# A change to a kernel

A Trainium2 kernel in raw Bass. Each change is traced through the code before it is run; then its result is given, and at the end why.

## The inputs

From the reference program:

~~~python
D_MODEL = 2048
BATCH = 1
SEQ = 256
DEPTH = 1
D_INNER_A = 3 * D_MODEL // 2
HEAD_DIM_A = 64
N_HEADS_A = D_INNER_A // HEAD_DIM_A
N_GROUPS_A = 8
HEADS_PER_GROUP = N_HEADS_A // N_GROUPS_A
D_STATE_A = 128
CONV_A = 4
CHUNK = 256
CONV_DIM_A = D_INNER_A + 2 * N_GROUPS_A * D_STATE_A
D_S5 = D_MODEL // 2
S5_GROUP = 16
N_GROUPS_S5 = D_S5 // S5_GROUP
S5_STATE = 64
D_FF = 256 * ((8 * D_MODEL // 3 + 255) // 256)
CONV_FFN = 3
EPS = 1e-6
DT_MIN = 1e-3
DT_MAX = 1e-1
EIG_MAX = -1e-4
IN_COLS = D_INNER_A + CONV_DIM_A + N_HEADS_A + D_S5 + 2 * D_MODEL
kernel_name = "hybrid_ssd_s5_gated_convffn"
~~~

The reference program's inputs, by name, type and shape:

~~~text
x: float32 [1, 256, 2048]
norm_mix_w: float32 [1, 2048]
w_in: float32 [1, 2048, 13360]
conv_a_w: float32 [1, 4, 5120]
conv_a_b: float32 [1, 5120]
dt_bias: float32 [1, 48]
a_log: float32 [1, 48]
d_a: float32 [1, 48]
norm_a_w: float32 [1, 3072]
w_proj_a: float32 [1, 3072, 2048]
s5_lam_re: float32 [1, 64, 64]
s5_lam_im: float32 [1, 64, 64]
s5_log_dt: float32 [1, 64]
s5_b_re: float32 [1, 64, 64, 16]
s5_b_im: float32 [1, 64, 64, 16]
s5_c_re: float32 [1, 64, 16, 64]
s5_c_im: float32 [1, 64, 16, 64]
s5_d: float32 [1, 1024]
w_s5_glu: float32 [1, 1024, 4096]
w_out: float32 [1, 2048, 2048]
norm_ffn_w: float32 [1, 2048]
w_up: float32 [1, 2048, 11264]
conv_ffn_w: float32 [1, 3, 11264]
conv_ffn_b: float32 [1, 11264]
w_down: float32 [1, 5632, 2048]
norm_final_w: float32 [2048]
~~~

## The kernel

This version passes the check below. Parts that the changes do not touch are left out, as marked.

~~~python
import math
from contextlib import ExitStack
import numpy as np
import concourse.bass as bass
from concourse import mybir
F32, F32R, I32 = mybir.dt.float32, mybir.dt.float32r, mybir.dt.int32
ALU, ACTF = mybir.AluOpType, mybir.ActivationFunctionType
ds = bass.ds
P = 128
L = 256
D_MODEL, D_INNER, D_S5, D_FF = 2048, 3072, 1024, 5632
HEADS, GROUPS = 48, 8
HPG = HEADS // GROUPS
HALF = HPG // 2
TPG = D_INNER // GROUPS // P
DT = 64 + HEADS
EPS, EIG_MAX = 1e-6, -1e-4
KT = D_MODEL // P
S5T = 32
RING = 4
UNIT = 4 * 256
ML = L + P
PHASES = {"u0": (1, 4, 1), "u": (3, 4, 3), "zx": (24, 4, 4), "bc": (8, 4, 4), "gate": (16, 4, 2),
          "proj": (8, 6, 2), "glu": (16, 2, 2), "out": (8, 4, 2), "up": (44, 4, 2), "down": (8, 11, 4)}
TOKEN_MAJOR = ("gate", "proj", "glu", "up")
MIXED = ("out", "down")
UNIT0, GROUP0, CHUNK0, N_UNITS, N_ALL, N_CHUNKS = {}, {}, {}, 0, 0, 0
for _n, (_g, _q, _b) in PHASES.items():
    UNIT0[_n], GROUP0[_n], CHUNK0[_n] = N_UNITS, N_ALL, N_CHUNKS
    N_UNITS += _g * _q
    if _n in TOKEN_MAJOR:
        N_CHUNKS += _g // 2
    elif _n in MIXED:
        N_CHUNKS += 3
        N_ALL += 2
    else:
        N_ALL += _g
PARM = {}
_at = 0
for _n, _w in (("norm_mix", 16), ("norm_ffn", 16), ("norm_final", 16), ("norm_a", 24), ("d_a", 24),
               ("conv_a_w", 160), ("conv_a_b", 40), ("conv_f_w", 264), ("conv_f_b", 88), ("s5_d", 8)):
# ... lines 42 to 48 stand in the diff
TWO_PI = 6.2831850
class Tally:
    def __init__(self, eng, sem):
        self.eng, self.sem, self.n, self.i, self.per, self.start = eng, sem, 0, None, 0, 0
    def enter(self, i, per, first=0):
        self.i, self.per, self.first, self.start = i, per, first, self.n
    def leave(self, turns):
        assert self.n - self.start == self.per, f"{self.n - self.start} steps in a turn, not {self.per}"
        self.i, self.n = None, self.start + (turns - self.first) * self.per
    def begun(self, ins):
        ins.then_inc(self.sem, 1)
        self.n += 1
    def hold(self, but=0):
        n = self.n - but
        self.eng.wait_ge(self.sem, n if self.i is None else self.i * self.per + (n - self.first * self.per))
    def done(self, ins):
        self.begun(ins)
        self.hold()
def build_program(nc, a, out):
    ctx = ExitStack()
    with ctx:
        base = nc.sbuf_base + -nc.sbuf_base % 64
        room = nc.sbuf_usable_end - base
        K = 1024
        def at(name, shape, dt, off):
            size = 4 * math.prod(shape[1:])
            assert off + size <= room, (name, off, size, room)
# ... lines 76 to 79 left out
        act16 = at("act16", [P, KT, 2 * L], F32R, 48 * K)
        zx = at("zx", [P, 24, 2, L], F32, 80 * K)
        y_hl = at("y_hl", [P, 24, 2 * L], F32R, 80 * K)
        vn = at("vn", [P, KT, L], F32, 80 * K)
        nw = at("nw", [P, KT, 2 * L], F32R, 80 * K)
# ... lines 85 to 90 left out
        xin = at("xin", [P, KT, L], F32, 152 * K)
        ub = at("ub", [P, 8, L], F32, 168 * K)
        h = at("h", [P, KT, L], F32, 168 * K)
# ... lines 94 to 112 left out
        wdt = at("wdt", [P, KT, 64], F32, 64 * K)
# ... lines 114 to 128 left out
        turned_down = at("turned_down", [P, 4, L], F32, 100 * K)
        flat = at("flat", [P, 4, 4, 2, 32], F32, 189 * K - 64)
        cpad4 = at("cpad4", [P, 4, L + 4], F32, 193 * K - 64)
        C = W + 21 * K
        hw = at("hw", [P, 2, L], F32, 189 * K)
        hsum = at("hsum", [P, 2, L], F32, C)
        fsum = at("fsum", [P, 2, 2, L], F32, C)
        tsum = at("tsum", [P, 2, L], F32, C + 2048)
        bst = at("bst", [P, L], F32, C + 2048)
        cpad = at("cpad", [P, 2, L + 4], F32, C + 4096)
        parm = at("parm", [P, N_PARM], F32, C + 6208)
        rs = at("rs", [P, L], F32, C + 8832)
        sq = at("sq", [P, 2, L], F32, 185 * K)
        sqacc = at("sqacc", [P, 2, L], F32, 187 * K)
        rcol = at("rcol", [P, 2, 1], F32, 184 * K)
        ident_end = at("ident_end", [P, P], F32, 184 * K + 64)
        ones = at("ones", [P, P], F32, C + 9856)
        s5k = at("s5k", [P, 2, S5T], F32, C + 10368)
        dtp = at("dtp", [P, 3], F32, C + 10624)
        scr = nc.dram_tensor("decay_rows", (HEADS, ML), F32).ap()
        merged_at = nc.dram_tensor("merged_blocks", (2, 4, 32, 4, 128), F32).ap()
        blocks_at = nc.dram_tensor("up_blocks", (4, 32, 4, 256), F32).ap()
        psum = ctx.enter_context(nc.psum_tensor("psum", [P, 8, 512], F32))
        BU = [psum[:, 4 + r, :].rearrange("p (k n) -> p k n", k=2) for r in range(4)]
        YS5, YS5_LAST = psum[:, 2, 0:L], psum[:, 5, 0:L]
        CB, XP = psum[:, 4, 0:ML], [psum[:, 5, 0:ML], psum[:, 6, 0:ML]]
        YY = [psum[:, 7, 0:L], psum[:, 7, L:2 * L], psum[:, 4, 0:L]]
        NS, WARM = psum[:, 7, 0:L], psum[:, 6, 0:P]
# ... lines 157 to 162 stand in the diff
        x_in, w_in = [[sem(f"{n}{k}") for k in range(4)] for n in ("x_in", "w_in")]
        parm_in, s5_in, h_in, out_done, scr_w = map(sem, ("parm_in", "s5_in", "h_in", "out_done", "scr_w"))
        dec_in = [sem("dec_in0"), sem("dec_in1")]
        hi_ready, lo_ready, unit_used, hsum_ready, sum_ready = map(
            sem, ("hi_ready", "lo_ready", "unit_used", "hsum_ready", "sum_ready"))
        dve_step, act_step, pool_step, const_ready = map(sem, ("dve_step", "act_step", "pool_step", "const_ready"))
        c_in, parm_rest, b0_in, b_in = map(sem, ("c_in", "parm_rest", "b0_in", "b_in"))
        xsq_sum, xwhi_ready, xwlo_ready, hw_ready, hwhi_ready, hwlo_ready = map(
            sem, ("xsq_sum", "xwhi_ready", "xwlo_ready", "hw_ready", "hwhi_ready", "hwlo_ready"))
        xsq_ready, sq_ready, sqacc_ready, ns_ready, rs_ready, v_ready, vhi_ready, vlo_ready = map(
            sem, ("xsq_ready", "sq_ready", "sqacc_ready", "ns_ready", "rs_ready", "v_ready", "vhi_ready", "vlo_ready"))
        dtp_in, dt_in, dt_exp, dt_row, dt_inv = map(
            sem, ("dtp_in", "dt_in", "dt_exp", "dt_row", "dt_inv"))
        wdt_in, wdt_ready, dts_ready, dt_half, dt_sum, dt_scaled = map(
            sem, ("wdt_in", "wdt_ready", "dts_ready", "dt_half", "dt_sum", "dt_scaled"))
        s5_square, s5_inv, s5p_ready, u_ready, iota_ready, angm_ready = map(
            sem, ("s5_square", "s5_inv", "s5p_ready", "u_ready", "iota_ready", "angm_ready"))
        ubs_ready, rot_free, bu_used, modulus_ready, state_ready, state_in = map(
            sem, ("ubs_ready", "rot_free", "bu_used", "modulus_ready", "state_ready", "state_in"))
        th_ready, sincos, bu_ready, ang_ready, tab_ready, x5_ready, y5_ready, cz_ready, y5_out, y5_gelu, y5_hi, y5_lo = map(
            sem, ("th_ready", "sincos", "bu_ready", "ang_ready", "tab_ready", "x5_ready", "y5_ready", "cz_ready",
                  "y5_out", "y5_gelu", "y5_hi", "y5_lo"))
        tap_ready = sem("tap_ready")
        z_done, conv_done, xbc_done, staged, cb_ready, xp_ready, scan_ready, exp_ready, m_ready, y_ready = map(
            sem, ("z_done", "conv_done", "xbc_done", "staged", "cb_ready", "xp_ready", "scan_ready", "exp_ready",
                  "m_ready", "y_ready"))
        half_hi, half_lo = sem("half_hi"), sem("half_lo")
# ... lines 190 to 195 stand in the diff
            sem, ("ga_sig", "gb_sig", "glu_sig", "m_sum", "m_hi", "m_lo", "conv2_done", "silu2_done", "f_sum",
                  "f_hi", "f_lo"))
        up_free, up_turned, cpad4_ready = map(sem, ("up_free", "up_turned", "cpad4_ready"))
        up_written, up_read = map(sem, ("up_written", "up_read"))
        out_free, out_turned, out_added, down_free, down_turned, down_added = map(
            sem, ("out_free", "out_turned", "out_added", "down_free", "down_turned", "down_added"))
        gate_free, proj_free, glu_free, m_turned, m_written, m_read = map(
            sem, ("gate_free", "proj_free", "glu_free", "m_turned", "m_written", "m_read"))
        block = ctx.enter_context(nc.Block())
        def col(name, n):
            return parm[:, ds(n + PARM[name], 1)]
        def group_bank(g):
            if GROUP0["out"] <= g < GROUP0["down"]:
                return 2 + 2 * (g - GROUP0["out"])
            return 2 * (g % 2)
        def sums(g, half):
            b = group_bank(g)
            return psum[:, b:b + 2, half * L:half * L + L]
        def chunk_banks(name, c):
            b = 2 * ((CHUNK0[name] + c) % 2)
            return psum[:, b:b + 2, :]
        def merged(t, c):
            at_c = t % 2 * L
            return gates[:, t // 2 + 4 * c, :, at_c:at_c + L]
        @block.sync
        def _(sp):
            def merged_write(c):
                sp.wait_ge(m_sum, c + 1)
                for q in range(4):
                    sp.dma_start(merged_at[c % 2, :, :, q, :].rearrange("j p x -> p j x"),
                                 flat_m[c % 2][32 * q:32 * q + 32, :, :, :, :].rearrange("p j s t b -> p j (s t b)")
                                 ).then_inc(m_written, 16)
            def merged_fetch(c):
                sp.wait_ge(m_written, 64 * c + 64)
                if c >= 2:
                    sp.wait_ge(m_turned, c - 1)
                sp.dma_start(quad_m[c % 2][:, :, :, :, :].rearrange("p q s t b -> p (q s t b)"),
# ... lines 233 to 241 left out
            def up_write(c):
                sp.wait_ge(up_free, c + 1)
                for q in range(4):
                    sp.dma_start(blocks_at[:, :, q, :].rearrange("j p x -> p j x"),
                                 flat[32 * q:32 * q + 32, :, :, :, :].rearrange("p j s t b -> p j (s t b)")
                                 ).then_inc(up_written, 16)
            def up_fetch(c):
                sp.wait_ge(up_written, c * 64 + 64)
                sp.dma_start(quad[:, :, :, :, :].rearrange("p q s t b -> p (q s t b)"),
                             blocks_at.rearrange("j p q x -> (j p) (q x)")).then_inc(up_read, 16)
            for c in range(4):
                sp.dma_start(xin[:, 4 * c:4 * c + 4, :], a["x"][:, 4 * c:4 * c + 4, :]).then_inc(x_in[c], 16)
                sp.dma_start(raw[:, c, :], a["w_u"][c]).then_inc(w_in[c], 16)
                if c == 1:
                    sp.dma_start(s5in[:, :, :], a["s5_lam"]).then_inc(s5_in, 16)
            for c in range(4):
                sp.dma_start(wdt[:, 4 * c:4 * c + 4, :],
                             a["w_dt"][c].rearrange("p (k n) -> p k n", k=4)[:, :, 0:64]).then_inc(wdt_in, 16)
            sp.wait_ge(const_ready, 2)
            for lo in (0, 64):
                sp.dma_start(dtp[lo:lo + HEADS, 0:2], a["dtp"]).then_inc(dtp_in, 16)
            for name in list(PHASES)[1:]:
                groups, quads, per = PHASES[name]
                if name == "zx":
                    sp.dma_start(parm[:, KT:], a["parm"][:, KT:]).then_inc(parm_rest, 16)
                    sp.dma_start(craw[:, :, :, :], a["s5_c"]).then_inc(c_in, 16)
                if name == "up":
                    w = a["w_up"].rearrange("(c g q) p (h n) -> c q h p g n", g=2, q=quads, h=2)
                    def up_units(i):
                        for j in range(4 * quads):
                            n, c, q, half = UNIT0[name] + j, j // (2 * quads), j % (2 * quads) // 2, j % 2
                            sp.wait_ge(lo_ready, i * (4 * quads) + (n - RING + 1))
                            sp.dma_start(raw[:, n % RING, :].rearrange("p (g n) -> p g n", g=2),
# ... lines 275 to 283 left out
                    with sp.Fori(2, groups // 4) as i:
                        up_units(i)
                    continue
                if name in TOKEN_MAJOR:
                    w = a["w_" + name].rearrange("(c g q) p (h n) -> c q h p g n", g=2, q=quads, h=2)
                    for j in range(groups * quads):
                        n, c, q, half = UNIT0[name] + j, j // (2 * quads), j % (2 * quads) // 2, j % 2
                        sp.wait_ge(lo_ready, n - RING + 1)
                        sp.dma_start(raw[:, n % RING, :].rearrange("p (g n) -> p g n", g=2), w[c, q, half]
# ... lines 293 to 295 left out
                if name in MIXED:
                    w = a["w_" + name].rearrange("(c g q) p (h n) -> c q h p g n", g=2, q=quads, h=2)
                    for j in range(groups * quads):
                        n, c, q, half = UNIT0[name] + j, j // (2 * quads), j % (2 * quads) // 2, j % 2
                        sp.wait_ge(lo_ready, n - RING + 1)
                        if c < 3:
                            sp.dma_start(raw[:, n % RING, :].rearrange("p (g n) -> p g n", g=2), w[c, q, half]
                                         ).then_inc(w_in[n % RING], 16)
                        else:
                            sp.dma_start(raw[:, n % RING, :], a["w_" + name][j]).then_inc(w_in[n % RING], 16)
                        merged_moves(n)
                        if name == "down" and j in (2, 10):
                            up_write(N_UP - 2 + j // 8)
                        if name == "down" and j in (3, 11):
                            up_fetch(N_UP - 2 + j // 8)
                    continue
                with sp.Fori(0, groups // per) as i:
                    for j in range(per * quads):
                        n = UNIT0[name] + j
                        sp.wait_ge(lo_ready, i * (per * quads) + (n - RING + 1))
                        at_j = 4 + j if name == "u" else j
                        sp.dma_start(raw[:, n % RING, :],
                                     a["w_" + name][ds(i * (per * quads) + at_j, 1), :, :]
                                     .rearrange("o p n -> (o p) n")).then_inc(w_in[n % RING], 16)
                        if name == "u" and 2 <= j < 10:
                            if j == 2:
                                sp.wait_ge(const_ready, 3)
                            r, g = (j - 2) // 2, j % 2
                            row = 32 * r + 16 * g
                            sp.dma_start(bz[row:row + 16, :, 64 * g:64 * g + 64],
                                         a["s5_b"][2 * r + g]).then_inc(b0_in, 16)
# ... lines 327 to 333 stand in the diff
            G = nc.gpsimd
            nc.gpsimd.memset(ones[:, :], 1.0).then_inc(const_ready, 1)
            nc.gpsimd.memset(dtp[:, :], 0.0).then_inc(const_ready, 1)
            nc.gpsimd.memset(bz[:, :, :], 0.0).then_inc(const_ready, 1)
            def load_b(blk):
                for r in range(4):
                    for g in range(2):
                        row = 32 * r + 16 * g
                        pool.dma_start(bz[row:row + 16, :, 64 * g:64 * g + 64],
                                       a["s5_b"][ds(blk * 8 + (2 * r + g), 1), :, :, :]
                                       .rearrange("o c k n -> (o c) k n")).then_inc(b_in, 16)
            def load_decay(g, half):
                rows = scr[ds(g * HPG + half * HALF, HALF), :]
                pool.dma_start(dec[half][:, :, :], rows.rearrange("(o h) n -> o h n", o=1).to_broadcast([P, HALF, ML])
                               ).then_inc(dec_in[half], 16)
            nc.gpsimd.memset(cz[:, :, :, :], 0.0).then_inc(const_ready, 1)
            nc.gpsimd.memset(cpad[:, :, :], 0.0).then_inc(const_ready, 1)
            nc.gpsimd.iota(iotai[:, :], pattern=[[1, L]], base=0, channel_multiplier=0).then_inc(const_ready, 1)
            step.done(nc.gpsimd.memset(ident[:, :], 0.0))
            nc.gpsimd.affine_select(out=ident[:, :], in_=ident[:, :], compare_op=ALU.not_equal, fill=1.0, base=0,
                                    pattern=[[-1, P]], channel_multiplier=1).then_inc(const_ready, 1)
            for m, keep in ((mask, ALU.is_gt), (mask_in, ALU.is_ge)):
                step.done(nc.gpsimd.memset(m[:, :], 1.0))
                for off, width in ((0, L), (L, P)):
                    nc.gpsimd.affine_select(out=m[:, off:off + width], in_=m[:, off:off + width], compare_op=keep,
                                            fill=0.0, base=0, pattern=[[1, width]],
                                            channel_multiplier=-1).then_inc(const_ready, 1)
# ... lines 361 to 413 left out
            def fold(blk, n=1):
                at_c = slice(4 * blk, 4 * (blk + n))
                def wide(k):
                    return s5p[:, k:k + 1, at_c].rearrange("p o j -> p j o").to_broadcast([P, 4 * n, 16])
# ... lines 418 to 452 left out
            dt = rs[0:DT, 0:P]
# ... lines 454 to 494 left out
            pool.wait_ge(y5_ready, 8)
            load_decay(0, 1)
            with pool.Fori(0, GROUPS - 1) as i:
                for half in range(2):
                    pool.wait_ge(y_ready, i * 2 + (half + 1))
                    load_decay(i + 1, half)
            pool.wait_ge(unit_used, UNIT0["out"])
            pool.wait_ge(m_read, 128)
            pool.dma_start(h[:, :, :], a["x"]).then_inc(h_in, 16)
            nc.gpsimd.memset(cpad4[:, :, :], 0.0).then_inc(cpad4_ready, 1)
            pool.wait_ge(unit_used, UNIT0["out"] + 4)
            step.done(nc.gpsimd.memset(ident_end[:, :], 0.0))
            nc.gpsimd.affine_select(out=ident_end[:, :], in_=ident_end[:, :], compare_op=ALU.not_equal, fill=1.0,
                                    base=0, pattern=[[-1, P]], channel_multiplier=1).then_inc(ident_ready, 1)
            for n in range(2):
                pool.wait_ge(ns_ready, n + 1)
                if n == 0:
                    pool.wait_ge(glu_free, 8)
                else:
                    pool.wait_ge(up_turned, N_UP)
                nc.gpsimd.memset(sqacc[:, :, :], 0.0).then_inc(sqacc_ready, 1)
                with pool.Fori(0, 8 - n) as i:
                    pool.wait_ge(sqacc_ready, i + (9 * n + 1))
                    pool.wait_ge(sq_ready, i + (8 * n + 1))
                    nc.gpsimd.tensor_tensor(sqacc[:, :, :], sqacc[:, :, :], sq[:, :, :],
                                            ALU.add).then_inc(sqacc_ready, 1)
            pool.wait_ge(sqacc_ready, 17)
            nc.gpsimd.tensor_tensor(sqacc[:, 0, :], sqacc[:, 0, :], sqacc[:, 1, :], ALU.add).then_inc(sqacc_ready, 1)
# ... lines 523 to 528 stand in the diff
            fn = nc.scalar.activation
            def split_hi(n, ahead=0):
                s = n % RING
                act.wait_ge(w_in[s], ahead * (16 // RING) + 16 * (n // RING + 1))
                if n >= RING:
                    act.wait_ge(unit_used, ahead + (n - RING + 1))
                fn(whi[:, s, :], raw[:, s, :], ACTF.Copy).then_inc(hi_ready, 1)
            def take_hsum(g, end, gi=0, ui=0):
                act.wait_ge(unit_used, ui + end)
                if g:
                    act.wait_ge(sum_ready, gi + g)
                fn(hsum[:, :, :], sums(g, 1), ACTF.Copy).then_inc(hsum_ready, 1)
            def root(count, to, nth):
                fn(rs[:, :], NS, ACTF.Ln, bias=EPS, scale=1.0 / count).then_inc(ns_free, 1)
                act.wait_ge(ns_free, nth)
                fn(rs[:, :], rs[:, :], ACTF.Exp, scale=-0.5).then_inc(to, 1)
            def phase(name):
                groups, quads, per = PHASES[name]
                return groups // per, per, quads, UNIT0[name], GROUP0[name]
            def squares(c):
                act.wait_ge(x_in[c], 16)
                fn(xsq[:, c], xin[:, 4 * c:4 * c + 4, :], ACTF.Square).then_inc(xsq_ready, 1)
            def weighed_hi(k):
                fn(nw[:, k, 0:L], xin[:, k, :], ACTF.Identity, scale=col("norm_mix", k)).then_inc(xwhi_ready, 1)
            act.dma_start(parm[:, 0:KT], a["parm"][:, 0:KT]).then_inc(parm_in, 16)
            act.wait_ge(const_ready, 1)
            fn(rs[:, 0:1], ones[:, 0:1], ACTF.Copy)
            act.wait_ge(parm_in, 16)
            for c in range(4):
                act.wait_ge(x_in[c], 16)
                for half, done in ((0, half_hi), (1, hi_ready)):
# ... lines 560 to 563 left out
                    fn(whi[:, c, w], raw[:, c, w], ACTF.Copy).then_inc(done, 1)
# ... lines 565 to 572 left out
            def normed_hi(c):
                act.wait_ge(v_ready, c + 1)
                fn(act16[:, 4 * c:4 * c + 4, 0:L], xin[:, 4 * c:4 * c + 4, :], ACTF.Copy).then_inc(vhi_ready, 1)
            fn(tsum[:, 0, 0:1], ones[:, 0:1], ACTF.Ln)
            act.wait_ge(dts_ready, 1)
            for k in range(2):
                fn(tsum[64 * k:64 * k + 64, 1, 0:P], DTS[64 - 64 * k:128 - 64 * k, k * P:k * P + P], ACTF.Copy
# ... lines 580 to 605 left out
            def sines(k, count):
                act.wait_ge(ang_ready, count)
                step.begun(fn(ang[:, 1, :], ang[:, 0, :], ACTF.Abs))
# ... lines 609 to 611 left out
                fn(tab[k][:, 0:2, :], ang[:, 1:2, :].to_broadcast([P, 2, L]), ACTF.Sin, scale=-TWO_PI,
                   bias=TWO_PI / 4).then_inc(tab_ready, 1)
            def group_tap(name, i, r):
# ... lines 615 to 619 left out
                for t in range(2):
# ... lines 621 to 624 left out
                    ins = fn(to.rearrange("p o n -> p (o n)"), cpad[:, t, 3:3 + L], ACTF.Identity,
                             scale=col("conv_a_w", q * 4 + 3), bias=col("conv_a_b", q))
# ... lines 627 to 666 left out
            fn(ubs[:, :], ub[:, 0, :], ACTF.Copy).then_inc(ubs_ready, 1)
# ... lines 668 to 680 left out
            def group_hi(g):
                act.wait_ge(yv_ready, g + 1)
                fn(y_hl[:, ds(g * TPG, TPG), 0:L], zx[:, ds(g * TPG, TPG), 1, :], ACTF.Copy).then_inc(yhi_ready, 1)
            def gate_turn(i, prev, last=False):
# ... lines 685 to 690 left out
                def stage(g):
                    fn(bst[:, :], bc[:, ds(g, 1), 0, :].rearrange("p o n -> p (o n)"), ACTF.Copy).then_inc(staged, 1)
                    fn(xst[:, :, :], zx[:, ds(g * TPG, TPG), 1, :], ACTF.Copy).then_inc(staged, 1)
# ... lines 694 to 730 left out
                fn(gates[:, i, :, :], chunk_banks("gate", i), ACTF.Copy).then_inc(gate_free, 1)
            for i in range(GROUPS):
                gate_turn(i, i - 1 if i else None, i == GROUPS - 1)
            def proj_turn(c):
                u0 = UNIT0["proj"] + c * 12
                for j in range(12):
# ... lines 737 to 747 left out
                    if c == 0 and j == 8:
                        act.wait_ge(y5_gelu, 1)
                        act.wait_ge(ylo_ready, 8)
                        fn(yb_hl[:, :, 0:L], ub[:, :, :], ACTF.Copy).then_inc(y5_hi, 1)
# ... lines 752 to 760 left out
            def merged_hi(c):
                act.wait_ge(m_turned, c + 1)
                fn(act16[:, 2 * c:2 * c + 2, 0:L], turned_m[c % 2][:, :, :], ACTF.Copy).then_inc(m_hi, 1)
# ... lines 764 to 775 left out
            def weighed_h_hi(g):
                act.wait_ge(hw_ready, g + 1)
                act.nop(nofuse=True)
                fn(nw[:, ds(g * 2, 2), 0:L], hw[:, :, :], ACTF.Copy).then_inc(hwhi_ready, 1)
            QUADRANTS = [(q, j) for q in range(4) for j in range(4)]
            def quadrants(to, name, c, first, last, free):
# ... lines 782 to 784 left out
                for q, j in QUADRANTS[first:last]:
                    ins = fn(to[32 * j:32 * j + 32, :, :, q, :].rearrange("p s t b -> p t s b"),
                             sums_at[32 * q:32 * q + 32, :, :, j, :], ACTF.Copy)
# ... lines 788 to 817 left out
            def take_blocks(c, cc):
# ... lines 819 to 821 left out
                for t in range(2):
                    ins = fn(flat[:, :, :, t, :].rearrange("p j s b -> p s j b"),
                             chunk_banks("up", cc)[:, t, :].rearrange("p (s j b) -> p s j b", s=4, j=4), ACTF.Copy)
# ... lines 825 to 828 left out
            def ff_hi(c, skip):
                act.wait_ge(f_sum, c + 1)
                fn(ff[:, ds(c * 2 + skip, 2), 0:L], fsum[:, :, 0, :], ACTF.Copy).then_inc(f_hi, 1)
# ... lines 832 to 856 left out
            up_pair(5, KT)
            with act.Fori(6, N_UP // 2) as i:
                up_pair(i, KT)
            def up_end(j):
                if j < 8:
                    up_step(j, N_UP - 1, 1, N_UP - 2, KT)
                else:
                    up_step(j - 8, None, 0, N_UP - 1, KT)
            for s in range(88):
                if s < 88 - RING:
                    split_hi(UNIT0["down"] + s + RING)
                if s < 16:
                    up_end(s)
                c, j = s // 22 - 1, s % 22
                if c >= 0 and j < 7:
                    parts = (0, 3, 6, 8, 10, 12, 14, 16)
                    if c and j == 0:
                        act.wait_ge(down_turned, c)
                    quadrants(quad_down, "down", c, parts[j], parts[j + 1], down_free)
                if c >= 0 and j in (9, 10):
                    act.wait_ge(down_added, c + 1)
                    squares_of(2 * c + j - 9, 9 + 2 * c + j - 8)
                if s == 76:
                    take_hsum(GROUP0["down"], UNIT0["down"] + 77)
                    act.wait_ge(sum_ready, GROUP0["down"] + 1)
                    squares_of(6, 16)
            act.wait_ge(sqacc_ready, 17)
            for n, (t, at_t) in enumerate(((0, slice(0, L)), (1, slice(0, P)), (1, slice(P, L)))):
                act.wait_ge(late_h, n + 1)
                fn(sq[:, t, at_t], h[:, KT - 2 + t, at_t], ACTF.Square).then_inc(sq_ready, 1)
                if t == 0:
# ... lines 888 to 897 stand in the diff
            V = nc.vector
            def split_lo(n, ahead=0):
                s = n % RING
                dve.wait_ge(hi_ready, ahead + (n + 1))
                V.tensor_tensor(wlo[:, s, :], raw[:, s, :], whi[:, s, :], ALU.subtract).then_inc(lo_ready, 1)
            def add_halves(to, g, gi=0):
                dve.wait_ge(hsum_ready, gi + (g + 1))
                V.tensor_tensor(to, sums(g, 0), hsum[:, :, :], ALU.add).then_inc(sum_ready, 1)
            def wide_rs(n):
                return rs[:, :].rearrange("p (o n) -> p o n", o=1).to_broadcast([P, n, L])
            def horner(to, x, coefs):
                step.done(V.tensor_scalar(to, x, coefs[0], None, ALU.mult))
                for c in coefs[1:]:
                    step.done(V.scalar_tensor_tensor(to, to, c, x, ALU.add, ALU.mult))
            def mul(to, x, y, op=ALU.mult):
                step.done(V.tensor_tensor(to, x, y, op))
            def weighed_lo(k):
                dve.wait_ge(xwhi_ready, k + 1)
                V.scalar_tensor_tensor(nw[:, k, L:2 * L], xin[:, k, :], col("norm_mix", k), nw[:, k, 0:L],
                                       ALU.mult, ALU.subtract).then_inc(xwlo_ready, 1)
            dve.wait_ge(parm_in, 16)
            for c in range(4):
                for half, ready, done in ((0, half_hi, half_lo), (1, hi_ready, lo_ready)):
                    for k in range(4 * c + 2 * half, 4 * c + 2 * half + 2):
                        weighed_lo(k)
                    dve.wait_ge(ready, c + 1)
                    w = slice(half * 2 * L, half * 2 * L + 2 * L)
                    V.tensor_tensor(wlo[:, c, w], raw[:, c, w], whi[:, c, w], ALU.subtract).then_inc(done, 1)
            dve.wait_ge(wdt_in, 64)
            V.tensor_tensor(wdt[:, :, :], wdt[:, :, :], parm[:, 0:KT].rearrange("p (k o) -> p k o", o=1)
                            .to_broadcast([P, KT, 64]), ALU.mult).then_inc(wdt_ready, 1)
# ... lines 929 to 940 left out
            def dt_inputs():
                dve.wait_ge(rs_ready, 1)
                for k in range(2):
                    rows = slice(64 * k, 64 * k + 64)
                    V.tensor_tensor(tsum[rows, 0, 0:P], tsum[rows, 0, 0:P], rs[rows, k * P:k * P + P], ALU.mult
# ... lines 946 to 955 left out
            def normed(c):
                for k in range(4 * c, 4 * c + 4):
                    ins = V.scalar_tensor_tensor(xin[:, k, :], xin[:, k, :], col("norm_mix", k), rs[:, :],
# ... lines 959 to 1013 left out
            def twice(x):
                return x.rearrange("p (o c) n -> p o (c n)", o=1).to_broadcast([P, 2, 2 * L])
# ... lines 1016 to 1028 left out
            def s5_inputs(count, last):
                dve.wait_ge(bu_used, count)
                ins = V.tensor_tensor(sx[:, :, :], rot[:, 0, :, :], rot[:, 1, ::-1, :], ALU.subtract)
                if last:
                    ins.then_inc(rot_free, 1)
                else:
                    step.begun(ins)
            def s5_scan(tile, last):
# ... lines 1037 to 1039 left out
                m = s5k[:, 1, ds(tile, 1)].to_broadcast([P, L])
                for k in range(2):
                    step.begun(V.tensor_tensor_scan(sx[:, k, :], m, sx[:, k, :], 0.0, ALU.mult, ALU.add))
# ... lines 1043 to 1050 left out
            def conv_pair(to, tile, taps, w, b, ready, tap_done=False, frm=cpad, only=None):
                for k in only or range(taps - (2 if tap_done else 1), -1, -1):
                    off = 3 - (taps - 1) + k
                    for t in range(2):
                        src, q = frm[:, t, off:off + L], tile + t
                        if k == taps - 1:
                            ins = V.tensor_scalar(to[t], src, col(w, q * taps + k), col(b, q), ALU.mult, ALU.add)
                        else:
                            if not (tap_done and k == taps - 2):
                                step.hold(but=1)
                            ins = V.scalar_tensor_tensor(to[t], src, col(w, q * taps + k), to[t], ALU.mult, ALU.add)
                        if k or not t:
                            step.begun(ins)
                if k == 0:
                    ins.then_inc(ready, 1)
            def s5_out(blk, sums_at):
                dve.wait_ge(y5_ready, blk + 1)
                to = ub[:, ds(blk, 1), :].rearrange("p o n -> p (o n)")
                V.scalar_tensor_tensor(to, to, col("s5_d", blk), sums_at, ALU.mult, ALU.add).then_inc(y5_out, 1)
# ... lines 1070 to 1140 left out
            def group_norm(g):
                dve.wait_ge(yrs_ready, g + 1)
                for k in range(TPG):
                    x = zx[:, ds(g * TPG + k, 1), 1, :].rearrange("p o n -> p (o n)")
                    ins = V.scalar_tensor_tensor(x, x, col("norm_a", g * TPG + k), rs[:, :], ALU.mult, ALU.mult)
# ... lines 1146 to 1151 left out
            def gate_turn(i, prev, first_scan=False, next_scan=True):
# ... lines 1153 to 1161 left out
                def blocks(half):
                    dve.wait_ge(exp_ready, i * 2 + (half + 1))
                    V.tensor_tensor(dec[half][:, :, :], dec[half][:, :, :],
                                    cbm[:, :].rearrange("p (o n) -> p o n", o=1).to_broadcast([P, HALF, ML]),
                                    ALU.mult).then_inc(m_ready, 1)
                def tokens():
# ... lines 1168 to 1172 left out
                    for k in range(2):
                        ins = V.tensor_tensor(
                            xtok[:, k, :].rearrange("p (h n) -> p h n", h=HPG),
                            XP[k].rearrange("p (h n) -> p h n", h=HPG),
                            dtt[:, k, ds(i * HPG, HPG)].rearrange("p (h o) -> p h o", o=1).to_broadcast([P, HPG, 64]),
# ... lines 1178 to 1214 left out
                for k in range(TPG):
                    x = zx[:, ds(i * TPG + k, 1), 1, :].rearrange("p o n -> p (o n)")
                    ins = V.scalar_tensor_tensor(x, x, col("d_a", i * TPG + k), YY[k], ALU.mult, ALU.add)
# ... lines 1218 to 1248 left out
            def merge(c):
# ... lines 1250 to 1259 left out
                for t in range(2):
                    ins = V.tensor_tensor(flat_m[c % 2][:, :, :, t, :].rearrange("p j s b -> p s j b"),
# ... lines 1262 to 1271 left out
                dve.wait_ge(m_hi, c + 1)
                to = act16[:, 2 * c:2 * c + 2, :]
                V.tensor_tensor(to[:, :, L:2 * L], turned_m[c % 2][:, :, :], to[:, :, 0:L], ALU.subtract).then_inc(m_lo, 1)
            def glu_turn(c):
                u0 = UNIT0["glu"] + c * 4
                for j in range(4):
                    split_lo(u0 + j + RING)
                    if c >= 2 and j == 0:
                        merged_back(c - 2)
                    if c >= 2 and j == 1:
                        merged_lo(c - 2)
                merge(c)
            for c in range(8):
                glu_turn(c)
            def weigh_h(g):
                if g:
                    dve.wait_ge(hwlo_ready, g)
                if g < 6:
                    dve.wait_ge(out_added, g // 2 + 1)
                else:
                    dve.wait_ge(sum_ready, GROUP0["out"] + (g - 5))
                for t in range(2):
                    ins = V.tensor_scalar(hw[:, t, :], h[:, ds(g * 2 + t, 1), :].rearrange("p o n -> p (o n)"),
                                          col("norm_ffn", g * 2 + t), None, ALU.mult)
                ins.then_inc(hw_ready, 1)
            def weigh_out(g):
                if g < 6:
                    dve.wait_ge(down_added, g // 2 + 1)
# ... lines 1300 to 1306 stand in the diff
                V.tensor_tensor(to[:, :, L:2 * L], hw[:, :, :], to[:, :, 0:L], ALU.subtract).then_inc(hwlo_ready, 1)
            def late_adds(t):
                g, k = GROUP0["down"] + 1, KT - 2 + t
                dve.wait_ge(late_sum, t + 1)
                mul(h[:, k, :], sums(g, 0)[:, t, :], h[:, k, :], ALU.add)
                if t == 0:
                    V.tensor_tensor(h[:, k, :], sums(g, 1)[:, t, :], h[:, k, :], ALU.add).then_inc(late_h, 1)
                else:
                    mul(h[:, k, :], sums(g, 1)[:, t, :], h[:, k, :], ALU.add)
                    dve.wait_ge(late_sum, 3)
                    for half in (slice(0, P), slice(P, L)):
                        V.tensor_tensor(h[:, k, half], LAST[:, half], h[:, k, half], ALU.add).then_inc(late_h, 1)
                dve.wait_ge(late_h, 2 * t + 1)
                step.begun(V.tensor_scalar(vn[:, k, :], h[:, k, :], col("norm_final", k), None, ALU.mult))
            def turn_chunk(c, quad, to, free, turned, added):
                dve.wait_ge(free, c + 1)
                if c:
                    dve.wait_ge(added, c)
                V.transpose(to[:, :, :], quad[:, :, :, :, :].rearrange("p s t q b -> p s (t q b)")
                            ).then_inc(turned, 1)
            def add_chunk(c, to, turned, added):
                hg = h[:, 4 * c:4 * c + 4, :]
                dve.wait_ge(h_in, 16)
                dve.wait_ge(turned, c + 1)
                V.tensor_tensor(hg, to[:, :, :], hg, ALU.add).then_inc(added, 1)
            def residual(name, r):
                g = GROUP0[name] + (r - 6)
                hg = h[:, 2 * r:2 * r + 2, :]
# ... lines 1335 to 1410 left out
            up_pair(5, KT)
            with dve.Fori(6, N_UP // 2) as i:
                step.enter(i, 22, 6)
                up_pair(i, KT)
                step.leave(N_UP // 2)
            def up_end(j):
                if j < 8:
                    up_step(j, N_UP - 1, N_UP - 2, KT)
                else:
                    up_step(j - 8, None, N_UP - 1, KT)
# ... lines 1421 to 1439 left out
            V.reciprocal(rcol[:, :, :], rcol[:, :, :]).then_inc(inv_ready, 1)
            step.hold()
            dve.wait_ge(row_ready, 1)
            for k0, k1 in PIECES:
                row = ROOT_T.rearrange("p (o n) -> p o n", o=1).to_broadcast([P, k1 - k0, L])
                V.tensor_tensor(vn[:, k0:k1, :], vn[:, k0:k1, :], row, ALU.mult).then_inc(v_ready, 1)
        @block.tensor
        def _(pe):
            mm = nc.tensor.matmul
            def unit(name, r, q, act, i=0):
# ... lines 1450 to 1461 left out
                for k in range(4):
                    row = 4 * q + k
                    if name == "u0":
                        pe.wait_ge(xwlo_ready, row + 1)
                        pe.wait_ge(half_lo if k < 2 else lo_ready, n + 1)
                    x = act[:, row + (KT if name == "down" and row >= KT else 0), :]
# ... lines 1468 to 1471 left out
                    for t in tiles:
                        mm(psum[:, b + t, :], whi[:, s, cols(t)], x, start=first, stop=False)
                    for t in tiles:
                        ins = mm(psum[:, b + t, L:2 * L], wlo[:, s, cols(t)], x[:, 0:L], start=False, stop=last)
                ins.then_inc(unit_used, 1)
            def unit_tokens(name, c, j, act, i=0):
# ... lines 1478 to 1504 left out
                for k in range(2):
                    row = 2 * j + k
                    row += KT if name == "down" and row >= KT else 0
                    for t in range(2):
                        x_hi, x_lo = (act[:, row, off + t * P:off + t * P + P] for off in (0, L))
# ... lines 1510 to 1523 left out
            for k in range(KT):
                ins = mm(DTS[64 * (k % 2):64 * (k % 2) + 64], wdt[:, k, :], xin[:, k, :], start=k < 2, stop=k >= KT - 2)
# ... lines 1526 to 1575 left out
            def gate_turn(i, prev):
# ... lines 1577 to 1599 left out
                if prev is None:
                    pe.wait_ge(dt_row, 1)
                    for k in range(2):
                        rows = slice(64 * k, 64 * k + HEADS)
                        nc.tensor.transpose(DTT[:, k, :], rs[rows, 0:P], ident[rows, rows])
# ... lines 1605 to 1637 left out
            def late_tile(t):
                _, quads, per = PHASES["down"]
                b = group_bank(GROUP0["down"] + 1) + t
                for q in (quads - 2, quads - 1):
# ... lines 1642 to 1645 left out
                    for k in range(4):
                        x, w = ff[:, 4 * q + k + KT, :], slice(k * L + t * P, k * L + t * P + P)
                        end = q == quads - 1 and k == 3
                        if t == 0:
                            mm(psum[:, b, :], whi[:, s, w], x, start=False, stop=False)
                        else:
                            mm(psum[:, b, L:2 * L], whi[:, s, w], x[:, L:2 * L], start=False, stop=False)
                        ins = mm(psum[:, b, L:2 * L], wlo[:, s, w], x[:, 0:L], start=False, stop=end)
                ins.then_inc(late_sum, 1)
                if t == 1:
                    for q in (quads - 2, quads - 1):
                        s = (UNIT0["down"] + (2 * per - 1) * quads + q) % RING
                        for k in range(4):
                            x, w = ff[:, 4 * q + k + KT, 0:L], slice(k * L + P, k * L + 2 * P)
# ... lines 1660 to 1670 left out
            for c in range(2):
                for j in range(8):
                    if c == 0:
                        pe.wait_ge(hwlo_ready, j + 1)
                    unit_tokens("up", c, j, nw)
                    if c == 0 and j == 7:
                        pe.wait_ge(sqacc_ready, 9)
                        ones_sum([sqacc[:, k, :] for k in range(2)]).then_inc(ns_ready, 1)
            with pe.Fori(1, N_UP // 2) as i:
                for c in range(2):
                    for j in range(8):
                        unit_tokens("up", c, j, nw, i)
            for c in range(3):
                for j in range(22):
                    if c == 0:
                        pe.wait_ge(f_lo, j + 1)
                    unit_tokens("down", c, j, ff)
            for r in (6, 7):
                for q in range(11 if r == 6 else 9):
                    unit("down", r, q, ff)
            late_tile(0)
            late_tile(1)
            pe.wait_ge(sqacc_ready, 19)
            for t in range(2):
                mm(SUM_T[:, t, :], sqacc[:, 0, t * P:t * P + P], ones[:, 0:1], start=True, stop=False)
            for t in range(2):
                pe.wait_ge(sq_ready, 17 + t)
                ins = mm(SUM_T[:, t, :], sq[:, 1, t * P:t * P + P], ones[:, 0:1], start=False, stop=True)
# ... lines 1699 to 1708 stand in the diff
    w = w.reshape(rows // 512, 4, P, cols // 256, 256).transpose(3, 0, 2, 1, 4)
    return np.ascontiguousarray(w).reshape(-1, P, UNIT)
def _pairs(x, y, width=P):
    lead = x.shape[:-1]
    x, y = x.reshape(*lead, -1, 1, width), y.reshape(*lead, -1, 1, width)
    return np.concatenate([x, y], axis=-2).reshape(*lead, -1)
def _tiles(v):
    return v.reshape(-1, P).T
def _conv(w):
    return w.reshape(w.shape[0], -1, P).transpose(2, 1, 0).reshape(P, -1)
def kernel(**inputs):
    import concourse.bacc as bacc
    from concourse.bass_utils import run_bass_kernel_spmd
    v = {k: np.asarray(x) for k, x in inputs.items()}
    w_in = v["w_in"][0]
    cut = np.cumsum([0, D_INNER, D_INNER, 1024, 1024, HEADS, D_S5, 2 * D_MODEL])
    z, x, b, c, dt, u, gate = (w_in[:, cut[k]:cut[k + 1]] for k in range(7))
    glu, up = v["w_s5_glu"][0], v["w_up"][0]
    cw, cb, fw, fb = v["conv_a_w"][0], v["conv_a_b"][0], v["conv_ffn_w"][0], v["conv_ffn_b"][0]
    def xbc_order(m):
        return np.concatenate([m[..., :D_INNER], _pairs(m[..., D_INNER:D_INNER + 1024], m[..., D_INNER + 1024:])], axis=-1)
    def halves(m):
        n = m.shape[-1] // 2
        return _pairs(m[..., :n], m[..., n:])
    a = {
        "x": np.ascontiguousarray(v["x"][0].reshape(L, KT, P).transpose(2, 1, 0)),
        "w_dt": _units(w_in[:, cut[4]:cut[4] + 256]), "w_u": _units(u), "w_zx": _units(_pairs(z, x, 256)),
# ... lines 1736 to 1753 left out
    out = nc.dram_tensor("out", (P, KT, L), F32, kind="ExternalOutput").ap()
# ... lines 1755 to 1758 left out
~~~

## The check

Each version is built for the chip and then run in the instruction-level simulator with its race detector on. The run must end, and the outputs must be finite and agree with the reference within bounds. A version can fail by a data race, a semaphore race, a deadlock, NaN or inf, wrong values, a read of memory that it has not written, or a refusal by the build. The simulator fills memory that was never written with NaN and refuses most reads of bytes that still belong to an earlier tile.

## Change 1, to the kernel above

~~~diff
--- before.py
+++ after.py
@@ -42,7 +42,8 @@
     PARM[_n] = _at
     _at += _w
 N_PARM = _at
-PIECES = [(0, 1), (1, 2)] + [(k, k + 2) for k in range(2, KT, 2)]
+POOL_PIECES = [(0, 2), (2, 4)]
+PIECES = [(4, 5), (5, 6)] + [(k, k + 2) for k in range(6, KT, 2)]
 N_UP = PHASES["up"][0] // 2
 LOG2E, LN2_HI, LN2_LO = 1.4426950408889634, 0.693359375, -2.12194440054690583e-4
 MAGIC = 12582912.0
@@ -157,6 +158,7 @@
         DTS = psum[:, 4, 0:L]
         SUM_T, ROOT_T = psum[:, 4:6, 0:1], psum[:, 6, 0:L]
         LAST = psum[:, 7, 0:L]
+        ROOT_AGAIN = psum[:, 7, 0:L]
         DTT = psum[:, 5:7, ML:ML + HEADS]
         def sem(name):
             return ctx.enter_context(nc.semaphore(name))
@@ -190,6 +192,7 @@
         ns_free, late_sum, late_h = map(sem, ("ns_free", "late_sum", "late_h"))
         ident_ready, sum_t_ready, root_ready, inv_ready, row_ready = map(
             sem, ("ident_ready", "sum_t_ready", "root_ready", "inv_ready", "row_ready"))
+        weighed_first, row_copied, pool_done = map(sem, ("weighed_first", "row_copied", "pool_done"))
         ysum_ready, yz_ready, ysq_ready, yns_ready, yrs_ready, yv_ready, yhi_ready, ylo_ready = map(
             sem, ("ysum_ready", "yz_ready", "ysq_ready", "yns_ready", "yrs_ready", "yv_ready", "yhi_ready", "ylo_ready"))
         ga_sig, gb_sig, glu_sig, m_sum, m_hi, m_lo, conv2_done, silu2_done, f_sum, f_hi, f_lo = map(
@@ -327,7 +330,7 @@
             for c, (k0, k1) in list(enumerate(PIECES))[::2]:
                 sp.wait_ge(v_ready, 4 + c + 1)
                 sp.dma_start(out[:, k0:k1, :], vn[:, k0:k1, :]).then_inc(out_done, 16)
-            sp.wait_ge(out_done, 16 * len(PIECES))
+            sp.wait_ge(out_done, 16 * (len(PIECES) + len(POOL_PIECES)))
         @block.gpsimd
         def _(pool):
             step = Tally(pool, pool_step)
@@ -523,6 +526,11 @@
             pool.wait_ge(sqacc_ready, 18)
             pool.wait_ge(sq_ready, 16)
             nc.gpsimd.tensor_tensor(sqacc[:, 0, :], sqacc[:, 0, :], sq[:, 0, :], ALU.add).then_inc(sqacc_ready, 1)
+            pool.wait_ge(weighed_first, 4)
+            pool.wait_ge(row_copied, 1)
+            for k0, k1 in POOL_PIECES:
+                row = rs[:, :].rearrange("p (o n) -> p o n", o=1).to_broadcast([P, k1 - k0, L])
+                nc.gpsimd.tensor_tensor(vn[:, k0:k1, :], vn[:, k0:k1, :], row, ALU.mult).then_inc(pool_done, 1)
         @block.scalar
         def _(act):
             step = Tally(act, act_step)
@@ -888,10 +896,16 @@
                     fn(tsum[:, 0, 0:1], ones[:, 0:1], ACTF.Sqrt)
             act.wait_ge(sum_t_ready, 1)
             fn(rcol[:, :, :], SUM_T, ACTF.Sqrt, bias=EPS, scale=1.0 / D_MODEL).then_inc(root_ready, 1)
+            act.wait_ge(row_ready, 2)
+            fn(rs[:, :], ROOT_AGAIN, ACTF.Copy).then_inc(row_copied, 1)
             for c, (k0, k1) in list(enumerate(PIECES))[1::2]:
                 act.wait_ge(v_ready, 4 + c + 1)
                 act.dma_start(out[:, k0:k1, :], vn[:, k0:k1, :]).then_inc(out_done, 16)
-            act.wait_ge(out_done, 16 * len(PIECES))
+                if c > 1:
+                    k0, k1 = POOL_PIECES[c // 2 - 1]
+                    act.wait_ge(pool_done, c // 2)
+                    act.dma_start(out[:, k0:k1, :], vn[:, k0:k1, :]).then_inc(out_done, 16)
+            act.wait_ge(out_done, 16 * (len(PIECES) + len(POOL_PIECES)))
         @block.vector
         def _(dve):
             step = Tally(dve, dve_step)
@@ -1300,7 +1314,11 @@
                 else:
                     dve.wait_ge(sum_ready, GROUP0["down"] + (g - 5))
                 for k in (2 * g, 2 * g + 1):
-                    step.begun(V.tensor_scalar(vn[:, k, :], h[:, k, :], col("norm_final", k), None, ALU.mult))
+                    ins = V.tensor_scalar(vn[:, k, :], h[:, k, :], col("norm_final", k), None, ALU.mult)
+                    if k < 4:
+                        ins.then_inc(weighed_first, 1)
+                    else:
+                        step.begun(ins)
             def weighed_h_lo(g):
                 dve.wait_ge(hwhi_ready, g + 1)
                 to = nw[:, ds(g * 2, 2), :]
@@ -1699,10 +1717,11 @@
             ins.then_inc(sum_t_ready, 1)
             pe.wait_ge(ident_ready, 1)
             pe.wait_ge(inv_ready, 1)
-            for t in range(2):
-                ins = nc.tensor.transpose(ROOT_T[:, t * P:t * P + P], rcol[:, t, :].to_broadcast([P, P]),
-                                          ident_end[:, :])
-            ins.then_inc(row_ready, 1)
+            for to in (ROOT_T, ROOT_AGAIN):
+                for t in range(2):
+                    ins = nc.tensor.transpose(to[:, t * P:t * P + P], rcol[:, t, :].to_broadcast([P, P]),
+                                              ident_end[:, :])
+                ins.then_inc(row_ready, 1)
     return nc
 def _units(w):
     rows, cols = w.shape
~~~

### Trace

1. Hunks in order.
 - Constants: `POOL_PIECES` covers vn rows 0:4, and `PIECES` now starts at row 4.
 - PSUM: `ROOT_AGAIN` names bank 7, columns 0:256, the bytes of `NS` and `LAST`.
 - Semaphores: `weighed_first`, `row_copied` and `pool_done`.
 - SP: the expression for the final out_done target changes.
 - Pool: two in-place multiplies on vn by `rs`.
 - ACT: a copy of bank 7 into `rs`, and two extra stores.
 - DVE: rows 0 to 3 of the weighing increment `weighed_first` instead of the step tally.
 - PE: the row transposes run twice, into bank 6 and then bank 7, and each pair increments `row_ready`.

2. Do the pieces cover the output? KT = 16. `PIECES` is (4,5), (5,6), (6,8), (8,10), (10,12), (12,14), (14,16), so seven entries. `POOL_PIECES` is (0,2), (2,4). Rows 0 to 15 are each written once.

3. Store counts. SP takes c = 0, 2, 4, 6, which is four stores. ACT takes c = 1, 3, 5. With `if c > 1`, c = 3 gives `POOL_PIECES[0]` after `pool_done` 1, and c = 5 gives `POOL_PIECES[1]` after `pool_done` 2. That is five ACT stores and nine in all. Both engines wait for 16 * (7 + 2) = 144, and 9 * 16 = 144. The inner rebinding of k0, k1 comes after the outer store and is replaced on the next trip.

4. v_ready. The printed `normed_hi` waits for `v_ready` up to c + 1 with slices of four tiles, so four earlier increments fit the offset. DVE's loop then adds seven, reaching 11. The largest wait is SP's c = 6, which is 4 + 7 = 11. It is met exactly.

5. weighed_first. `weigh_out(g)` loops over k = 2g, 2g+1. Rows 0 and 1 come at g = 0, rows 2 and 3 at g = 1: four increments against `pool.wait_ge(weighed_first, 4)`. The call sites are left out, but `if g < 6` is a Python comparison, so g is a Python integer and `k < 4` evaluates at build. All four increments must have arrived, so no subset can pass the wait.

6. Does removing four tally steps break a DVE hold? `begun` advances `n` only when it attaches an increment, so target and real count fall together. Inside a hardware loop `leave` would assert on a changed count, but a Python g outside `enter` leaves no such turn. The `step.hold()` before the DVE multiplies still covers rows 4 to 13 from `weigh_out` and 14, 15 from `late_adds`, which use `step.begun`. Rows 0 to 3 are no longer touched by DVE there. A `hold(but=1)` belongs to `conv_pair`, whose turns end with `up_end`, before the first down chunk can be added.

7. Bank 7 reuse: can PE write `ROOT_AGAIN` while DVE still reads `LAST`? The reads are `V.tensor_tensor(h[:, k, half], LAST[:, half], ...)`, raising `late_h` to 2 and 3. ACT's third square waits `late_h` 3 and raises `sq_ready` to 18. PE waits `sq_ready` 17 + t, hence 18, before its SUM_T tail, and then waits `inv_ready`. Both `LAST` reads have completed. ACT's older read of `NS` ended at the second root, on whose result the up phase depends. Closed by `pe.wait_ge(sq_ready, 17 + t)`.

8. Bank collisions at the end. After `row_ready` 1, DVE reads `ROOT_T` in bank 6 while PE writes bank 7. After `row_ready` 2, ACT reads bank 7 while DVE may still read bank 6. The Trainium skill's PSUM page says pairs on different banks run clean. SUM_T is in banks 4 and 5, and its reader, the Sqrt, raised `root_ready` earlier. No engine pair shares a bank here.

9. row_ready as a shared counter. Both increments come from PE transposes, and the tensor engine page says its matmuls complete in program order. So value 1 means the bank 6 row, and value 2 means both rows. DVE's `>= 1` stays true after the second, and ACT's 2 needs both.

10. Writing `rs`: who may still read it? `rs` spans C+8832 to C+9856. `parm` is 656 words, 2624 bytes, ending at C+8832, and `ones` starts at C+9856, so neither neighbour is touched. `rs` last held the FFN root, read while the up chunks are scaled; those lines are left out. Those readers produce the data behind `ff`, which PE consumes after `pe.wait_ge(f_lo, j + 1)` before reaching the late tiles. ACT's new write sits after `row_ready` 2, downstream of all of that. The final multiply takes `ROOT_T`, not `rs`, and the printed final weighing uses only `norm_final`. No late reader appears in the printed lines.

11. Pool operands. vn and `rs` are SBUF, F32, 128 partitions; the row broadcast has step 0 along the middle dimension, shape [P, 2, 256] on all sides. Pool touches no PSUM: the row goes through the ACT copy, and `pool.wait_ge(row_copied, 1)` orders it. The GPSIMD page warns that consecutive Pool instructions are no barrier between cores. The two multiplies touch disjoint vn rows and the preceding one writes `sqacc`, so none reads another's output.

12. Store after Pool. ACT waits `pool_done` 1 before rows 0:2 and 2 before rows 2:4. The page says completion means the data has landed in SBUF on all eight cores. Each core goes through its instructions in order, so the second cannot complete on all cores before the first.

13. Does vn 0:4 hold the right values for Pool? vn lies at 80K with 1 KiB per row, so rows 0 to 3 are 80K to 84K. `turned_down` starts at 100K. `nw` overlays 80K, but its last readers are the up matmuls, before any down chunk. Each row is h times norm_final, and `ROOT_AGAIN` transposes the same `rcol` with the same `ident_end`, so values equal the other rows'.

14. Could it block? PE's second pair waits on nothing new. ACT waits on PE; Pool waits on DVE and ACT; ACT's later stores wait on Pool and DVE. At its first new wait ACT has already issued everything PE needs, namely `sq_ready` 18 and `root_ready`. No cycle. Three more semaphores on roughly 135 named ones stay below the 256 on the core, of which some are reserved.

15. Weighing. No fault was found. The riskiest new access is the write of bank 7 over `LAST`, closed by the `sq_ready` 18 wait through `late_h` 3; next is the ACT write over `rs`, closed by the `f_lo` chain, with its readers partly unseen. The forecast is that this version passes.

Verdict before the run: it passes the check (chance of passing: 90 in 100).

### Result

The version passed the check. It also gave the right result on a Trainium2 chip.

## Why change 1 passed

A near version failed with a data race:

~~~text
PsumBankConflict: PSUM bank conflict (core 0): Activation READ(psum) and the earlier DVE READ(psum) both use PSUM bank 6, partitions 0-31, and nothing orders them: the earlier instruction is DVE instruction #1683 and engine Activation is only synchronized with DVE instructions through #1676.
Prior Instruction I-7694 : DVE TensorTensor out=[dt.float32@vn_55_set+3584:[[4096, 128], [1, 512]]] in=[dt.float32@vn_55_set+3584:[[4096, 128], [1, 512]], dt.float32@psum_set+3072:[[4096, 128], [0, 2], [1, 256]]] op=AluOpType.mult  update:S[v_ready]++1
[cut]
~~~

From that version to this one:

~~~diff
--- before.py
+++ after.py
@@ -159,4 +159,5 @@
         SUM_T, ROOT_T = psum[:, 4:6, 0:1], psum[:, 6, 0:L]
         LAST = psum[:, 7, 0:L]
+        ROOT_AGAIN = psum[:, 7, 0:L]
         DTT = psum[:, 5:7, ML:ML + HEADS]
         def sem(name):
@@ -896,6 +897,6 @@
             act.wait_ge(sum_t_ready, 1)
             fn(rcol[:, :, :], SUM_T, ACTF.Sqrt, bias=EPS, scale=1.0 / D_MODEL).then_inc(root_ready, 1)
-            act.wait_ge(row_ready, 1)
-            fn(rs[:, :], ROOT_T, ACTF.Copy).then_inc(row_copied, 1)
+            act.wait_ge(row_ready, 2)
+            fn(rs[:, :], ROOT_AGAIN, ACTF.Copy).then_inc(row_copied, 1)
             for c, (k0, k1) in list(enumerate(PIECES))[1::2]:
                 act.wait_ge(v_ready, 4 + c + 1)
@@ -1717,8 +1718,9 @@
             pe.wait_ge(ident_ready, 1)
             pe.wait_ge(inv_ready, 1)
-            for t in range(2):
-                ins = nc.tensor.transpose(ROOT_T[:, t * P:t * P + P], rcol[:, t, :].to_broadcast([P, P]),
-                                          ident_end[:, :])
-            ins.then_inc(row_ready, 1)
+            for to in (ROOT_T, ROOT_AGAIN):
+                for t in range(2):
+                    ins = nc.tensor.transpose(to[:, t * P:t * P + P], rcol[:, t, :].to_broadcast([P, P]),
+                                              ident_end[:, :])
+                ins.then_inc(row_ready, 1)
     return nc
 def _units(w):
~~~

The easiest break is at the end, where two engines need the same reciprocal root row. DVE multiplies `PIECES` straight from `ROOT_T`, bank 6. Pool cannot read PSUM, so ACT copies the row into `rs` for it. Nothing orders ACT's copy after DVE's seven multiplies, and nothing needs to: PE transposes the row twice, and ACT reads the second one, `fn(rs[:, :], ROOT_AGAIN, ACTF.Copy)`, in bank 7, after `act.wait_ge(row_ready, 2)`.

The near version copied `ROOT_T` after `row_ready` 1. Its message names the pair: an ACT read against DVE #1683, which reads `psum_set+3072`, that is 6 × 512, bank 6. Its output, `vn_55_set+3584`, is 14 × 256, so rows 14 and 15, the last piece. Both are reads. The rule comes from the message and from the Trainium skill's PSUM page: two engines may not use one bank and quadrant at once, reads against reads included.

Moving the copy to bank 7 is safe because `LAST` there is finished. DVE's two `LAST` reads raise `late_h` to 2 and 3, ACT's third late square follows, and PE passes `pe.wait_ge(sq_ready, 17 + t)` at 18 first. This version also gave the right result on the chip. No chip run of the near version is shown.

The trace in hindsight. Step 8 decided it: ACT reads bank 7 "while DVE may still read bank 6", so the unordered pair shares no bank. That is the hazard the near version's message shows. Step 15 ranked the write over `LAST` as riskiest instead; step 7 closes that one correctly, since the late squares bring `sq_ready` to 16, 17 and 18.

Recounted: nine stores make 144, `v_ready` reaches 11, and `parm` takes 656 words and ends at C+8832.

Step 10 rested on left-out lines for the earlier readers of `rs`, and step 5 inferred a Python `g` for `weigh_out`, whose calls are not printed. The pass settles both for the simulator, and the chip run gave right values.

To carry over. When a change lets a second engine read a PSUM result that another engine is still reading, check that the two reads are ordered or lie in different banks, because two reads collide as well; then check that the new bank's earlier readers are finished.
